# A change to a kernel

A Trainium2 kernel in raw Bass. Each change is traced through the code before it is run; then its result is given, and at the end why.

## The inputs

From the reference program:

~~~python
D_MODEL = 1024
BATCH = 1
SEQ = 1024
DEPTH = 1
DEC_BATCH = 8
DEC_SEQ = 1
PAST_LEN = 2048
PAGE_SIZE = 128
RW_HEADS = 8
RW_HEAD = 64
RW_WIDTH = RW_HEADS * RW_HEAD
DECAY_LORA = 64
AAA_LORA = 64
GATE_LORA = 128
RW_COLS = 3 * RW_WIDTH + DECAY_LORA + AAA_LORA + GATE_LORA
RW_GN_EPS = 1e-5 * RW_HEAD * RW_HEAD
DA_HEADS = 4
DA_QK = 64
DA_V = 2 * DA_QK
DA_QK_WIDTH = 2 * DA_HEADS * DA_QK
DA_V_WIDTH = DA_HEADS * DA_V
DA_COLS = 2 * DA_QK_WIDTH + DA_V_WIDTH
GATE_COLS = 2 * D_MODEL
IN_COLS = RW_COLS + DA_COLS + GATE_COLS
D_FF = 128 * ((8 * D_MODEL // 3 + 127) // 128)
ROPE_THETA = 10000.0
Q_BLOCK = 128
NORM_EPS = 1e-6
F32 = jnp.float32
kernel_name = "rwkv7_diffattn_macaron_hybrid_step"
~~~

The reference program's inputs, by name, type and shape:

~~~text
x_prompt: float32 [1, 1024, 1024]
x_sample: float32 [8, 1, 1024]
cache_k: float32 [1, 160, 128, 8, 64]
cache_v: float32 [1, 160, 128, 4, 128]
state_wkv: float32 [1, 8, 8, 64, 64]
state_shift: float32 [1, 8, 1792]
page_table: int32 [8, 16]
ffn1_norm: float32 [1, 1024]
ffn1_up: float32 [1, 1024, 5632]
ffn1_down: float32 [1, 2816, 1024]
mix_norm: float32 [1, 1024]
w_in: float32 [1, 1024, 5376]
gate_bias: float32 [1, 2048]
rw_mu: float32 [1, 1792]
rw_w0: float32 [1, 512]
rw_w2: float32 [1, 64, 512]
rw_a0: float32 [1, 512]
rw_a2: float32 [1, 64, 512]
rw_g2: float32 [1, 128, 512]
rw_k_k: float32 [1, 512]
rw_k_a: float32 [1, 512]
rw_r_k: float32 [1, 8, 64]
rw_ln_w: float32 [1, 512]
rw_ln_b: float32 [1, 512]
da_lq1: float32 [1, 64]
da_lk1: float32 [1, 64]
da_lq2: float32 [1, 64]
da_lk2: float32 [1, 64]
da_subln: float32 [1, 512]
w_proj_a: float32 [1, 512, 1024]
w_proj_b: float32 [1, 512, 1024]
w_out: float32 [1, 1024, 1024]
ffn2_norm: float32 [1, 1024]
ffn2_up: float32 [1, 1024, 5632]
ffn2_down: float32 [1, 2816, 1024]
final_norm: float32 [1024]
~~~

## The kernel

This version passes the check below. Parts that the changes do not touch are left out, as marked.

~~~python
import concourse.bass as bass
from concourse import mybir
from concourse.alu_op_type import AluOpType as ALU
from contextlib import ExitStack
import math
import numpy as np
F32 = mybir.dt.float32
F32R = mybir.dt.float32r
I32 = mybir.dt.int32
ACT = mybir.ActivationFunctionType
AX = mybir.AxisListType.X
ds = bass.ds
P = 128
D = 1024
KT = D // P
NP = 1024
NS = 8
NT = NP + NS
NCH = 3
# ... lines 20 to 22 left out
FT = 22
GROUP = 8
RW = 512
RW_COLS = 3 * RW + 256
ZT = RW_COLS // P
HP = 4
QT0, VT0, GT0 = ZT, ZT + 2 * HP, ZT + 3 * HP
GT = 2 * KT
C = 128
NC = NP // C
# ... lines 33 to 39 left out
SCALE = 64 ** -0.5
LOGDECAY = -math.exp(-0.5)
LEVELS = 5
PRODUCTS = [("b11", 0), ("t1", 4), ("t2", 2), ("b21", 0), ("t3", 2), ("t4", 6), ("b22", 4)]
NPROD = len(PRODUCTS)
# ... lines 45 to 49 left out
BEGIN = (CONV, 0)
PRODUCTS_OF = tuple(NPROD * (FT - b) for b in BEGIN)
# ... lines 52 to 73 left out
CONST_AT = {}
# ... lines 75 to 78 left out
def shape_constants():
# ... lines 80 to 102 left out
    inv = (np.float32(10000.0) ** (-np.arange(32, dtype=np.float32) / np.float32(32))).astype(np.float32)
# ... lines 104 to 112 left out
SIDE = sorted([(1, 3, "rows", 0, 0), (1, 4, "rows", 1, 0), (2, 1, "self", 0, 0), (15, 3, "z_rows", 0, 0)]
# ... lines 114 to 116 left out
NSIDE = len(SIDE)
# ... lines 118 to 120 left out
LINES = [
    [("x_loaded0", 16), ("a11_in_one", 16 * (FT - CONV)), ("k_back", 16), ("a11_in", 16 * FT)], [("x_loaded1", 16), ("a12_in_one", 16 * (FT - CONV)), ("q_back", 16), ("a12_in", 16 * FT)],
    [("x_loaded2", 16), ("a21_in_one", 16 * (FT - CONV)), ("cum_back0", 16), ("a21_in", 16 * FT)],
    [("x_loaded3", 16), ("a22_in_one", 16 * (FT - CONV)), ("cum_back1", 16), ("a22_in", 16 * FT)], [("x_loaded4", 16), ("state_loaded", 16 * NS)],
    [("x_loaded5", 16), ("g2_loaded", 16)], [("x_loaded6", 16), ("gd_back", 16)], [("x_loaded7", 16), ("lora_loaded", 32)],
    [("g_stored0_one", 32 * 6), ("x_saved", 16 * KT), ("gate_saved0", 8 * GT), ("g_stored0", 16 * FT)],
    [("params_loaded2", 16 * len(PARAMS)), ("g_stored1_one", 32 * 6), ("gate_saved1", 8 * GT), ("g_stored1", 16 * FT)],
    [("g_stored2_one", 32 * 6), ("rotary_loaded", 16), ("v_stored", 32), ("g_stored2", 16 * FT)], [("x_spilled0_one", 16), ("q_saved", 16 * HP), ("kk_back", 16 * HP), ("x_spilled0", 64)],
    [("x_spilled1_one", 16), ("k_saved", 16 * HP), ("b_back", 16 * HP), ("x_spilled1", 64)], [("x_in0_one", 16), ("k_stored0", 16 * HP), ("kp_back", 16 * HP), ("x_in0", 16)],
    [("x_in1_one", 16), ("k_stored1", 16 * HP), ("r_back", 16 * HP), ("x_in1", 16)], [("p_in_one", 64), ("row_stored", 32), ("v_back", 16 * HP), ("p_in", 64)],
# ... lines 131 to 144 stand in the diff
    [("ps_read_one", 6 * (FT - CONV)), ("q_diag", NS), ("ck_akr", NC), ("ps_read", 6 * FT)],
    [("gate_ready_one", FT - CONV), ("wsam_made", HP), ("ck_arb", NC), ("gate_ready", 2 * FT)],
# ... lines 147 to 158 stand in the diff
    [("s_max_all", 1), ("ck_kt", NC), ("b11_ready", 4), ("t2_ready", 2)],
]
PRIMED = {
# ... lines 162 to 164 left out
class Events(dict):
    def __init__(self, nc, ctx):
        super().__init__()
        self.nc, self.ctx, self.base = nc, ctx, {}
        for line in LINES:
            shared, total = self.make(line[0][0]), 0
# ... lines 171 to 183 left out
    def at(self, name, n):
        return self[name], n + self.base.get(name, 0)
def build(nc, A):
    ctx = ExitStack()
    with ctx:
        ev = Events(nc, ctx)
# ... lines 190 to 192 left out
        def at(name, cols, offset=None, dt=F32):
            if offset is None:
                offset = place[0]
                place[0] = (place[0] + cols * 4 + 31) // 32 * 32
            return nc.alloc_sbuf_tensor_at(name, [P, cols], dt, offset=offset)
# ... lines 198 to 204 left out
        def cols(name, first, n):
            return at(name, n, arena + first * TILE)[:, :]
        T = at("tmp", 2 * NT)[:, :].rearrange("p (s n) -> p s n", n=NT)
        rstd = at("rstd", NT)[:, :]
        rmix = at("rstd_mix", NT)[:, :]
# ... lines 210 to 216 left out
        small = at("small", 64)[:, :]
# ... lines 218 to 228 left out
        def K(name, n=None):
            width = n or dict(CONST_COLS)[name]
            first = CONST_AT[name]
            if first >= CONST_AT[LOOP_CONSTS]:
                first -= CONST_AT[LOOP_CONSTS]
                return masks[:, first:first + width]
            return const[:, first:first + width]
# ... lines 236 to 245 left out
        Q = tiles("q_rot", 0, HP)
        Kr = tiles("k_rot", 4, HP)
        rot = tiles("rotary", 28, 2)
        Vtok = cols("v_tok", 24, 8 * 512).rearrange("p (t n) -> p t n", n=512)
        kst = [cols(f"k_out{s}", 39, 1024)[:, 512 * s:512 * s + 512].rearrange("p (t n) -> p t n", n=P) for s in range(2)]
        srows = cols("sample_rows", 36, 1024)
        kring = cols("key_ring", 30, 8 * 512).rearrange("p (g j n) -> p g j n", g=2, j=4)
        prod = cols("kq_prod", 28, 4 * 512)
        SC = cols("score_sums", 34, 1024)
        lw2 = cols("lora_w2a2", 35, 1024)[:, 0:512]
        Qdg = cols("q_diag", 35, 1024)[:, 512:1024]
# ... lines 257 to 259 left out
        fac = tiles("factor", 36, 1)[:, 0, :]
        ring = tiles("z_ring", 37, 2)
# ... lines 262 to 268 stand in the diff
        Wp = cols("s_weights", 35, 512)
        sm = rstd[:, 0:512]
        osum = rstd[:, 512:1024]
        smax, ssum, sexp = sm[:, 0:64], sm[:, 128:192], sm[:, 192:256]
        wself = sm[:, 256:288]
        qrow = [rstd[:, 512 * s:512 * s + 512] for s in range(2)]
        smaxp, vw = sm[:, 352:416], sm[:, 416:420]
# ... lines 276 to 359 left out
        PS = ctx.enter_context(nc.psum_tensor("ps", [P, 8, 512], F32))
        PSf = PS[:, :, :].rearrange("p a n -> p (a n)")
# ... lines 362 to 364 left out
        def ps4(bank, first=0, n=64):
# ... lines 366 to 428 left out
        def bc(a, n):
            return a.broadcast_to([a.shape[0], a.shape[1], n])
# ... lines 431 to 434 left out
        def over_both(a):
            return a.unsqueeze(1).unsqueeze(1).broadcast_to([a.shape[0], 2, HP, a.shape[1]])
        def heads8(a):
            return a.rearrange("p x h n -> p (x h) n")
        halves = (slice(0, 64), slice(64, 128))
# ... lines 440 to 442 left out
        def settle(eng):
            if eng is nc.scalar:
                nc.scalar.activation(idle[:, 0:1], idle[:, 1:2], ACT.Copy)
# ... lines 446 to 453 stand in the diff
            return PS[:, bank, :].rearrange("p (x h n) -> p x h n", x=2, h=HP)
        def two_banks(bank, first):
            return PS[:, bank:bank + 2, first:first + HP * 64].rearrange("p x (h n) -> p x h n", h=HP)
        T1_PS, DX_PS, DY_PS, U_PS = [by_head(b) for b in (0, 1, 2, 7)]
        R_PS, LO_PS, L_PS, ABA_PS = [two_banks(b, n) for b, n in ((3, 0), (3, 256), (5, 0), (5, 256))]
        AKA_PS, AKR_PS, ABR_PS = [PS[:, b:b + 2, :].rearrange("p x (h n) -> p x h n", h=HP) for b in (5, 3, 5)]
# ... lines 460 to 472 stand in the diff
        @block.sync
        def _(sp):
# ... lines 475 to 484 left out
            def quarter(m, name, slot, j, s, k):
                up = wsrc[("ffn1_up", "ffn2_up")[m]]
                sp.dma_start(slot, up[:, k:k + 4, (j + s * FT) * P:(j + s * FT + 1) * P]).then_inc(ev[of(m, name)], 16)
            def block_loads(m):
# ... lines 489 to 495 left out
                for j in range(j0 + 1, FT):
                    done, sums = (j - j0 - 1) * NPROD, (j - j0 - 1) * 4
                    sp.wait_ge(*ev.at(of(m, "op_low"), done + 2))
                    sp.wait_ge(*ev.at(of(m, "sum_made"), sums + 3))
                    quarter(m, "a21_in", A21, j, 1, 0)
                    sp.wait_ge(*ev.at(of(m, "op_low"), done + 3))
                    sp.wait_ge(*ev.at(of(m, "sum_made"), sums + 4))
# ... lines 503 to 508 left out
                for g, (f0, n) in enumerate(GROUPS2):
                    for i in range(KT // 2):
                        for s in range(2):
                            if g == 0 and i == 0:
                                sp.wait_ge(*ev.at(of(m, "op_low"), PRODUCTS_OF[m] - (1 if m == 1 and s == 0 else 0)))
# ... lines 514 to 546 left out
            sp.dma_start(Kr, k_save.rearrange("h p n -> p h n")).then_inc(ev["k_back"], 16)
            sp.dma_start(Q, q_save.rearrange("h p n -> p h n")).then_inc(ev["q_back"], 16)
# ... lines 549 to 558 left out
            sp.wait_ge(*ev.at("scores_done", STEPS))
# ... lines 560 to 596 left out
        def _(pool):
# ... lines 598 to 704 left out
            for half in range(2):
                pool.wait_ge(*ev.at(f"kv_moved{half}", 2 * HP))
                pool.dma_start(A["v_prompt"][0, 0, half * 512:half * 512 + 512].rearrange("(t p) h d -> p t (h d)", p=P),
                               Vtok[:, 4 * half:4 * half + 4, :]).then_inc(ev["v_stored"], 16)
            pool.wait_ge(*ev.at("side_moved", SIDE_AT["rows", 1, 0]))
# ... lines 710 to 720 left out
            for n in range(UNITS):
# ... lines 722 to 729 left out
                if n >= ZT:
                    pool.wait_ge(*ev.at(f"gate_made{s}", p - ZPAIRS + 1))
                    pool.dma_start(g_save[n - ZT], T[:, s, :]).then_inc(ev[f"gate_saved{s}"], 16)
# ... lines 733 to 745 left out
                if n == 16:
                    pool.wait_ge(*ev.at("side_moved", SIDE_AT["z_rows", 0, 0]))
# ... lines 748 to 757 left out
            pool.wait_ge(*ev.at("z_stored0", 16 * ring_before(ZT)))
            pool.wait_ge(*ev.at("z_stored1", 16 * ring_before(ZT + 1)))
# ... lines 760 to 778 left out
            def bonus_products(c):
                cols = slice(c * C, NT if c == NC - 1 else (c + 1) * C)
                if c == NC - 1:
                    pool.wait_ge(*ev.at("rows_saved", 160))
                nc.gpsimd.tensor_tensor(Kf[:, :, cols], Rf[:, :, cols], Kf[:, :, cols], ALU.mult).then_inc(ev["ck_rk"], 1)
# ... lines 784 to 798 left out
                mask(c, 1)
            for done in ("kk_back", "b_back", "kp_back", "r_back"):
# ... lines 801 to 807 stand in the diff
            queries(0)
            first_masks(0)
# ... lines 810 to 829 left out
            for j in range(NCH):
                b = third_of(j)
                pool.wait_ge(*ev.at("y_used", NCH + j + 1))
                nc.gpsimd.tensor_tensor(CUM[:, :, b], CUM[:, :, b], ybonus[:, :, b], ALU.add).then_inc(ev["y_added"], 1)
            pool.wait_ge(*ev.at("ya_split", NCH))
# ... lines 835 to 845 left out
            pool.wait_ge(*ev.at("yb_split", NCH))
# ... lines 847 to 867 left out
            pool.wait_ge(*ev.at("product_done", last + 1))
            pool.dma_start(X2[:, 0:4, :], x_save[0:4].rearrange("k p n -> p k n")).then_inc(ev["x_in0"], 16)
            pool.wait_ge(*ev.at("product_done", last + 2))
# ... lines 871 to 873 left out
            pool.wait_ge(*ev.at("product_done", last + 7))
# ... lines 875 to 879 left out
        def _(act):
# ... lines 881 to 1049 left out
            for u in range(3 * HP):
# ... lines 1051 to 1053 left out
                if u == 3:
                    act.wait_ge(*ev.at("lam_sums", 1))
                    sc.activation(small[:, 0:2], PS[:, 7, 0:2], ACT.Exp).then_inc(ev["lam_exp"], 1)
                if u > HP:
                    move_rows(u - HP - 1)
            def side_move(i, k, kind, a, j):
                act.wait_ge(*ev.at("side_made", i + 1))
                src, third = PS[:, 6 + i % 2, :], slice(j * CH, (j + 1) * CH)
                if kind == "rows":
                    sc.activation(srows[0:NS, 512 * a:512 * a + 512], src[0:NS], ACT.Copy).then_inc(ev["side_moved"], 1)
                if kind == "q":
                    if a >= 2:
                        act.wait_ge(*ev.at("k_used1", 2 * (a - 1)))
                    sc.activation(qrow[a % 2], src, ACT.Copy).then_inc(ev["side_moved"], 1)
                if kind == "self":
# ... lines 1069 to 1071 left out
                    last.then_inc(ev["side_moved"], 1)
                if kind == "z_rows":
                    act.wait_ge(*ev.at("z_stored0", 16 * ring_before(ZT)))
                    sc.activation(zrow[0:9 * ZT, :], src[0:9 * ZT, 0:P], ACT.Copy).then_inc(ev["side_moved"], 1)
                if kind == "w":
                    if a and j == 0:
                        act.wait_ge(*ev.at("cum_made", 2 * a))
                    sc.activation(run[:, third], src[:, 0:CH], ACT.Sigmoid, bias=param("rw_w0", a)).then_inc(ev["side_moved"], 1)
                if kind == "a":
                    if a and j == 0:
                        act.wait_ge(*ev.at("prep_stored", 4 * 16 * a))
                    sc.activation(bh[:, third], src[:, 0:CH], ACT.Sigmoid, bias=param("rw_a0", a)).then_inc(ev["side_moved"], 1)
                if kind == "kk":
                    sc.activation(kktok[:, 0:16], src[:, 0:16], ACT.Sqrt)
                    sc.activation(kktok[0:NS, 16:18], src[0:NS, 16:18], ACT.Sqrt).then_inc(ev["side_moved"], 1)
                if kind == "back":
                    now = slice(3 * j * P, 3 * j * P + 3 * P if j < 2 else NT)
                    sc.activation(fac[:, now], src[:, 0:now.stop - now.start], ACT.Copy).then_inc(ev["side_moved"], 1)
            def squares(h):
# ... lines 1091 to 1093 left out
                sc.activation(kkh, kf[:, h, :], ACT.Copy, scale=param("rw_k_k", h)).then_inc(ev["kk_scaled"], 1)
# ... lines 1095 to 1099 left out
                sc.activation(fac, kkh, ACT.Square).then_inc(ev["kk_sq"], 1)
# ... lines 1101 to 1104 left out
            def factors(h):
                act.wait_ge(*ev.at("kk_made", h + 1))
                act.wait_ge(*ev.at("side_moved", SIDE_AT["a", h, 2]))
# ... lines 1108 to 1135 left out
            sc.activation(wsam, wsam, ACT.Exp, scale=LOGDECAY).then_inc(ev["w_sample"], 1)
            sc.activation(span, span, ACT.Exp, scale=LOGDECAY).then_inc(ev["ck_span"], 1)
            def sample_exp():
                act.wait_ge(*ev.at("s_shifted", 2))
# ... lines 1140 to 1156 stand in the diff
                    act.wait_ge(*ev.at("cum_back1", 16))
                for h in range(HP):
                    last = sc.activation(Pb[:, h, :], CUMX[h][:, c, :], ACT.Exp, scale=LOGDECAY)
                last.then_inc(ev["ck_p"], 1)
                for h in range(HP):
                    last = sc.activation(Pinv[:, h, :], CUMX[h][:, c, 1:C + 1], ACT.Exp, scale=-LOGDECAY)
# ... lines 1163 to 1175 stand in the diff
                if step == STEPS - 2:
                    act.wait_ge(*ev.at("cum_back0", 16))
                    act.wait_ge(*ev.at("gate_saved0", 8 * GT))
                    act.wait_ge(*ev.at("gate_saved1", 8 * GT))
# ... lines 1180 to 1191 stand in the diff
                    if FILL_STEP[4 * b + 3] == step:
                        act.wait_ge(*ev.at("value_used", 4 * b + 4))
                        sc.activation(osum, PS[:, 7, :], ACT.Copy).then_inc(ev["osum_moved"], 1)
            def move(c, k, dst):
                act.wait_ge(*ev.at("ck_tok", 3 * c + k + 1))
                sc.activation(dst, TOK_PS[k], ACT.Copy).then_inc(ev["ck_tok_moved"], 1)
# ... lines 1198 to 1200 left out
            def solution(p, half):
                act.wait_ge(*ev.at("ck_u", 2 * p + half + 1))
                q = halves[half]
                sc.activation(heads8(Us)[q], heads8(U_PS)[q], ACT.Copy, scale=-1.0).then_inc(ev["ck_u_moved"], 1)
            act.wait_ge(*ev.at("o_sample", NS))
            sc.activation(osq_sample, Q[:, :, NP:NT], ACT.Square).then_inc(ev["o_sq"], 1)
# ... lines 1207 to 1209 left out
            sc.activation(rmix[:, NP:NT], PS[:, 3, P:P + NS], ACT.Copy, scale=1.0 / P).then_inc(ev["o_rows"], 1)
            for c in range(NC + 1):
# ... lines 1212 to 1214 left out
                if c:
                    act.wait_ge(*ev.at("ck_r", p + 1))
                    sc.activation(Rs, R_PS, ACT.Copy).then_inc(ev["ck_r_moved"], 1)
                    if c == NC:
                        act.wait_ge(*ev.at("y_sample_in", 1))
                        sc.activation(Bf[:, :, NP:NT], CUM[:, :, NP:NT], ACT.Square).then_inc(ev["y_sample_sq"], 1)
                    solution(p, 0)
                if c < NC:
                    t1_move(c, 1)
                    act.wait_ge(*ev.at("ck_lo", c + 1))
                    sc.activation(LO[halves[0]], LO_PS[halves[0]], ACT.Copy).then_inc(ev["ck_lo_moved"], 1)
# ... lines 1226 to 1229 left out
                if c:
                    act.wait_ge(*ev.at("ck_y", p + 1))
                    sc.activation(CUM[:, :, p * C:(p + 1) * C], Y_PS, ACT.Copy)
                    sc.activation(Bf[:, :, p * C:(p + 1) * C], Y_PS, ACT.Square).then_inc(ev["ck_y_out"], 1)
# ... lines 1234 to 1242 left out
            sc.activation(Rf[:, 0, :], Rf[:, 0, :], ACT.Sqrt).then_inc(ev["y_root"], 1)
            act.wait_ge(*ev.at("o_inverse", 2 * HP))
            sc.activation(rmix, rmix, ACT.Sqrt).then_inc(ev["o_root"], 1)
            split(0, AT_MERGE)
            for j in range(NCH):
                b = third_of(j)
                act.wait_ge(*ev.at("y_used", 2 * NCH + j + 1))
                sc.activation(YA[0][:, :, b], CUM[:, :, b], ACT.Copy).then_inc(ev["ya_high"], 1)
# ... lines 1251 to 1264 left out
            def turned_halves(k):
                act.wait_ge(*ev.at("d_made", k + 1))
                sc.activation(X[:, k, :], X[:, k, :], ACT.Copy, scale=norm2(k)).then_inc(ev["x_scaled2"], 1)
                act.wait_ge(*ev.at("x_scaled2", k + 1))
                sc.activation(T1x[:, 0, 0, k, :], X[:, k, 0:HALF], ACT.Copy).then_inc(ev["t1_high"], 1)
            def square(k):
                if k >= 3:
                    act.wait_ge(*ev.at("sq_added", KT - 1 + k - 2))
                sc.activation(T[:, k % 2, :] if k else rstd, X[:, k, :], ACT.Square).then_inc(ev["sq_made"], 1)
            def lower_high(k):
                sc.activation(B2x[:, :, 0, k - 4, :], halved(X[:, k, :]), ACT.Copy, scale=norm2(k)).then_inc(ev["b2_high"], 1)
# ... lines 1276 to 1309 left out
        def _(dve):
            ev.prime(dve, "vector")
            v = nc.vector
            def in_turn(instruction):
                dve.drain()
# ... lines 1315 to 1520 left out
                    in_turn(v.tensor_copy(vsam[:, h, :], T[:, s, NP:NT]).then_inc(ev["vsam_made"], 1))
# ... lines 1522 to 1545 left out
            def decay_sums(h):
# ... lines 1547 to 1550 left out
                    done = v.tensor_tensor_scan(now, K("ones", C if 0 < c < NC else MID), now, 0.0, ALU.mult, ALU.add)
# ... lines 1552 to 1565 left out
                in_turn(v.tensor_tensor(cumx[:, :, 1:MID + 1], r3[:, :, 0:MID], bc(mid, MID), ALU.subtract).then_inc(ev["cum_made"], 1))
            def inverse_norms(h):
                dve.wait_ge(*ev.at("side_moved", SIDE_AT["kk", h, 0]))
                in_turn(v.tensor_scalar(kktok, kktok, 1e-12, None, ALU.max))
                in_turn(v.reciprocal(kktok, kktok).then_inc(ev["norm_inverse"], 1))
            def unit_keys(h):
                dve.wait_ge(*ev.at("side_moved", SIDE_AT["back", h, 2]))
# ... lines 1573 to 1575 left out
            for n in range(UNITS):
# ... lines 1577 to 1582 left out
                in_turn(v.tensor_tensor(ch3(z), dense[s], ch3(rmix), ALU.mult).then_inc(ev[f"psum_free{s}"], 1))
                if n < ZT:
# ... lines 1585 to 1591 left out
                    in_turn(v.tensor_copy(zlast[:, :, m:m + 1], z[:, NP - 1:NT].unsqueeze(2)).then_inc(ev["z_last"], 1))
# ... lines 1593 to 1617 left out
            def sample_softmax(piece):
                if piece == 0:
                    dve.wait_ge(*ev.at("s_max_all", 1))
                    dve.wait_ge(*ev.at("side_moved", SIDE_AT["self", 0, 0]))
                    in_turn(v.tensor_tensor(smax, smax, sself, ALU.max))
                    in_turn(v.tensor_tensor(VIEW_SC, VIEW_SC, pages(smax), ALU.subtract).then_inc(ev["s_shifted"], 1))
                    in_turn(v.tensor_tensor(sself, sself, smax, ALU.subtract).then_inc(ev["s_shifted"], 1))
                if piece == 1:
                    dve.wait_ge(*ev.at("s_exp", 2))
                    in_turn(v.tensor_reduce(smx, SC.rearrange("p (b g m) -> p b m g", b=NS, g=PAGES), AX, ALU.add)\
                        .then_inc(ev["s_sum_part"], 1))
                if piece == 2:
                    dve.wait_ge(*ev.at("s_sum", 1))
                    in_turn(v.tensor_tensor(ssum, sexp, PS[:, 7, 0:64], ALU.add))
                    in_turn(v.memset(PS[:, 7, :], 0.0))
                    in_turn(v.tensor_tensor(strip_sum, K("ident_stack")[:, 0:HP], K("ident_stack")[:, 32:32 + HP], ALU.add))
                    in_turn(v.reciprocal(ssum, ssum))
                    odd = ssum.rearrange("p (n a) -> p a n", a=2)[:, 1]
                    in_turn(v.tensor_scalar(odd, odd, small[:, 3:4], None, ALU.mult))
                    in_turn(v.tensor_tensor(VIEW_SC, VIEW_SC, pages(ssum), ALU.mult))
                    in_turn(v.tensor_tensor(sexp, sexp, ssum, ALU.mult))
                    two = SC.rearrange("p (n a) -> p a n", a=2)
                    in_turn(v.tensor_tensor(Wp, two[:, 0], two[:, 1], ALU.subtract).then_inc(ev["s_weights"], 1))
                    two = sexp.rearrange("p (n a) -> p a n", a=2)
                    in_turn(v.tensor_tensor(wself, two[:, 0], two[:, 1], ALU.subtract).then_inc(ev["s_weights"], 1))
                    dve.wait_ge(*ev.at("s_weights", 2))
            def sample_out(b):
                in_turn(v.tensor_tensor(vw.unsqueeze(2), vsam[:, :, b:b + 1],
                                wself.rearrange("p (b h) -> p h b", b=NS)[:, :, b:b + 1], ALU.mult))
                dve.wait_ge(*ev.at("osum_trans", b + 1))
# ... lines 1648 to 1665 stand in the diff
                dve.wait_ge(*ev.at("o_rows", qi + 1))
                in_turn(v.tensor_scalar(rmix[:, b], rmix[:, b], 0.0, EPS, ALU.max, ALU.add))
# ... lines 1668 to 1694 stand in the diff
            dve.wait_ge(*ev.at("value_used", 4 * NS))
            in_turn(v.memset(Ss[0], 0.0).then_inc(ev["ck_s"], 1))
            dve.wait_ge(*ev.at("ck_span", 1))
            dve.wait_ge(*ev.at("masks_loaded", 16))
            def wide(name):
                return K(name).unsqueeze(1).broadcast_to([P, 2 * HP, C])
            def blocks(c):
                x = heads8(Xs[c % 2])
                dve.wait_ge(*ev.at("ck_blocks", c + 1))
                if c:
                    dve.wait_ge(*ev.at("ck_mask", level(c - 1, LEVELS - 1)))
# ... lines 1706 to 1708 left out
            def level_sums(c, l):
                x, y = heads8(Xs[c % 2]), heads8(Ys[c % 2])
                if l < LEVELS - 1:
                    dve.wait_ge(*ev.at("ck_dx", c * (LEVELS - 1) + l + 1))
# ... lines 1713 to 1721 left out
            def next_state(p):
# ... lines 1723 to 1725 left out
                in_turn(v.tensor_tensor(new, new, bc(span[:, :, p:p + 1], 64), ALU.mult).then_inc(ev["ck_s"], 1))
# ... lines 1727 to 1731 left out
            def centred_values(c):
                dve.wait_ge(*ev.at("ck_tok_moved", 3 * c + 1))
# ... lines 1734 to 1745 left out
            def token_rows(p):
                cols = slice(p * C, NT if p == NC - 1 else (p + 1) * C)
# ... lines 1748 to 1750 left out
                in_turn(v.tensor_copy(Rf[:, 1, cols], PS[:, 7, n:2 * n]).then_inc(ev["ck_rows_in"], 1))
                in_turn(v.reciprocal(Rf[:, 0, cols], Rf[:, 0, cols]).then_inc(ev["y_inverse"], 1))
            ROW_OF = [0, 0, 1, 2, 2, 3, 3, 4, 4]
            def state_step(k):
                h, part = divmod(k, 9)
                S, n = St[:, h], 5 * h + ROW_OF[part]
                row = rowring[:, n % 2].rearrange("p j b -> p b j")
                if part in (0, 2, 3, 5, 7):
                    dve.wait_ge(*ev.at(f"row_back{n % 2}", 32 * (n // 2 + 1)))
                if part == 0:
                    in_turn(v.tensor_tensor(stm, S, row, ALU.mult).then_inc(ev["row_used"], 1))
                if part == 1:
                    in_turn(v.tensor_reduce(sa, stm, AX, ALU.add))
                if part == 2:
                    in_turn(v.tensor_tensor(S, S, row, ALU.mult).then_inc(ev["row_used"], 1))
                if part == 3:
                    in_turn(v.tensor_tensor(stm, sa.unsqueeze(2).broadcast_to([P, NS, 64]), row, ALU.mult).then_inc(ev["row_used"], 1))
# ... lines 1768 to 1774 left out
                if part == 7:
                    in_turn(v.tensor_tensor(stm, S, row, ALU.mult).then_inc(ev["row_used"], 1))
# ... lines 1777 to 1852 left out
            for j in range(NCH):
                b, scale = third_of(j), spread_at(3 * NCH + j)
# ... lines 1855 to 1960 left out
        def _(pe):
# ... lines 1962 to 2124 left out
            def turn_rows(i):
# ... lines 2126 to 2129 left out
                for half in range(2):
# ... lines 2131 to 2136 left out
                    last.then_inc(ev["kv_trans"], 1)
            for u in range(3 * HP):
# ... lines 2139 to 2142 left out
                if u == 2:
                    pe.wait_ge(*ev.at("lam_prod", 1))
                    mm(PS[:, 7, 0:1], K("top_ones"), small[:, 2:3], start=True, stop=True)
                    mm(PS[:, 7, 1:2], K("bottom_ones"), small[:, 2:3], start=True, stop=True).then_inc(ev["lam_sums"], 1)
# ... lines 2147 to 2150 left out
            heads = const[:, CONST_AT["top_ones"]:CONST_AT["top_ones"] + 2 * P].rearrange("p (a n) -> p a n", a=2)[:, :, 0]
            def side_piece(i, k, kind, a, j):
                if i >= 2:
                    pe.wait_ge(*ev.at("side_moved", i - 1))
# ... lines 2155 to 2157 left out
                if kind == "rows":
                    pe.wait_ge(*ev.at("vsam_made" if a else "ksam_made", HP if a else 1))
# ... lines 2160 to 2168 left out
                if kind == "z_rows":
                    pe.wait_ge(*ev.at("z_last", ZT))
# ... lines 2171 to 2191 left out
                last.then_inc(ev["side_made"], 1)
# ... lines 2193 to 2196 left out
            pe.wait_ge(*ev.at("side_moved", NSIDE))
# ... lines 2198 to 2201 left out
            def sample_sums():
                pe.wait_ge(*ev.at("s_sum_part", 1))
                pe.wait_ge(*ev.at("k_used1", 4 * NS // 2))
                mm(PS[:, 7, 0:64], K("ones"), smaxp, start=True, stop=True).then_inc(ev["s_sum"], 1)
# ... lines 2206 to 2217 left out
            def turn_sums(b):
                pe.wait_ge(*ev.at("osum_moved", b + 1))
                for h in range(HP):
# ... lines 2221 to 2261 stand in the diff
                        weight_values(k)
                for b in range(NS):
                    if FILL_STEP[4 * b + 3] == step - 1:
                        turn_sums(b)
# ... lines 2266 to 2274 stand in the diff
                    if FILL_STEP[f] == step and (step >= FIRST or f % 4 == 0):
                        weight_values(f)
            pe.wait_ge(*ev.at("v_back", 16 * HP))
            SQUARES = [(0, 0), (1, 1), (0, 1), (1, 0)]
            def blocks(c):
# ... lines 2280 to 2282 left out
                if c:
                    pe.wait_ge(*ev.at("ck_aka", c))
# ... lines 2285 to 2292 left out
                last.then_inc(ev["ck_blocks"], 1)
            def lower_products(c, l):
# ... lines 2295 to 2298 left out
                else:
                    pe.wait_ge(*ev.at("ck_x_level", c * (LEVELS - 1) + l))
# ... lines 2301 to 2305 left out
            def level_products(c, l):
# ... lines 2307 to 2312 left out
                if l < LEVELS - 1:
# ... lines 2314 to 2317 left out
                    last.then_inc(ev["ck_dx"], 1)
# ... lines 2319 to 2328 left out
            def turn(c, k, src):
                for h in range(HP):
                    last = nc.tensor.transpose(TOK_PS[k][:, h], src[:, h], K("ident"))
                last.then_inc(ev["ck_tok"], 1)
            def right_side(p):
                art, old = ar[p % 2], Ss[p % 2]
                pe.wait_ge(*ev.at("ck_tok_moved", 3 * p + 3))
                pe.wait_ge(*ev.at("ck_aka", p + 1))
# ... lines 2337 to 2377 left out
            def token_rows(p):
                cols = slice(p * C, NT if p == NC - 1 else (p + 1) * C)
                n = cols.stop - cols.start
# ... lines 2381 to 2384 left out
                for h in range(HP):
                    mm(PS[32 * h:32 * h + 2, 7, 0:n], row_scale, Bf[:, h, cols], start=True, stop=True)
                for h in range(HP):
                    last = mm(PS[32 * h:32 * h + 2, 7, n:2 * n], row_bonus[:, h], Kf[:, h, cols], start=True, stop=True)
# ... lines 2389 to 2395 stand in the diff
            last.then_inc(ev["o_sums"], 1)
            for c in range(NC + 1):
# ... lines 2398 to 2409 left out
                if c:
                    pe.wait_ge(*ev.at("ck_r_moved", p + 1))
                    pe.wait_ge(*ev.at("ck_y_level", level(p, LEVELS - 1)))
# ... lines 2413 to 2429 left out
                if run_level:
                    if c == 0:
                        pe.wait_ge(*ev.at("o_rows", 2 * HP))
# ... lines 2433 to 2468 left out
                pe.wait_ge(*ev.at("ck_tok_moved", 3 * c + 1))
# ... lines 2470 to 2597 left out
~~~

## The check

Each version is built for the chip and then run in the instruction-level simulator with its race detector on. The run must end, and the outputs must be finite and agree with the reference within bounds. A version can fail by a data race, a semaphore race, a deadlock, NaN or inf, wrong values, a read of memory that it has not written, or a refusal by the build. The simulator fills memory that was never written with NaN and refuses most reads of bytes that still belong to an earlier tile. The race detector takes semaphore waits and drains, with what follows from them, as order. Queue order serves between TensorE's matmuls and transposes, except in the row-tile case below; on another engine it does not order a compute instruction's write after an earlier compute instruction's read, whatever the distance. It also counts as data races, when nothing orders them, two engines on one PSUM bank and 32-partition quadrant, reads included; two matmuls from different row tiles of one tiling mode into one bank and quadrant; and two Pool instructions in which different Q7 cores both read or both write the same 16 partitions, the cores being counted from each operand's start partition. A wait on an engine's compute instruction covers its earlier compute instructions. Most reads of SBUF or PSUM bytes last written under another tensor's name are refused, padding included.

## Change 1, to the kernel above

~~~diff
--- before.py
+++ after.py
@@ -131,14 +131,14 @@
     [("pages_loaded", 16), ("kept_in_one", 32), ("masks_loaded", 16), ("x_back", 32)], [("l_in_one", 64), ("z_rows_stored", 32), ("wkv_stored", 16), ("l_in", 64)],
     [("state_stored", 16 * NS)],
     [("x_moved0", 9), ("kv_moved0", 8), ("probs_made", 64), ("ck_t1_moved", NC * LEVELS)],
-    [("x_moved1", 9), ("kv_moved1", 8), ("w_moved", 32), ("y_root", 1)],
-    [("x_high", 9), ("side_moved", NSIDE), ("o_moved", 32), ("ck_tok_moved", 24), ("ya_high", NCH)],
+    [("x_moved1", 9), ("kv_moved1", 8), ("w_moved", 27), ("y_root", 1)],
+    [("x_high", 9), ("side_moved", NSIDE), ("o_moved", 27), ("ck_tok_moved", 24), ("ya_high", NCH)],
     [("x_squared", 9), ("lam_exp", 1), ("z_act", 2), ("s_exp", 2), ("osum_moved", NS), ("ck_r_moved", NC), ("yb_high", NCH)],
     [("rstd_moved", 3), ("kk_scaled", HP), ("o_sq", 1), ("ck_u_moved", 2 * NC), ("merge_high", KT)],
     [("t_high_one", 11), ("kk_sq", HP), ("ck_y_out", NC), ("y_moved1", 4)], [("op_high_one", PRODUCTS_OF[0]), ("ck_lo_moved", NC), ("o_root", 1), ("op_high", NPROD * FT)],
     [("tok_clear", 1), ("par_moved", 2), ("x_scaled", 9), ("rope_done", 8), ("z_place", ZT), ("neg_max", 64),
      ("ck_lt", NC), ("yb_full", NCH), ("merge_full", KT), ("y_moved0", 5)],
-    [("x_low", 9), ("vsam_made", HP), ("z_last", ZT), ("w_ready", 32), ("ck_aka", NC), ("yb_split", NCH),
+    [("x_low", 9), ("vsam_made", HP), ("z_last", ZT), ("w_ready", 27), ("ck_aka", NC), ("yb_split", NCH),
      ("merged", KT)],
     [("op_low_one", PRODUCTS_OF[0]), ("ksam_made", 1), ("s_self_prod", 1), ("s_max_part", 1), ("s_shifted", 2), ("s_sum_part", 1),
      ("s_weights", 2), ("o_sample", NS), ("ck_x", NC), ("wkv_made", 1), ("op_low", NPROD * FT)],
@@ -147,12 +147,12 @@
     [("t_raw_one", 8), ("run_made", HP), ("ck_x_level", NC * (LEVELS - 1)), ("d_made", 4), ("t3_ready", 1)],
     [("kk_made", HP), ("ck_y_level", NC * LEVELS), ("ya_split", NCH), ("merge_a_free", KT)], [("t_low_one", 7), ("z_mixed", ZT), ("ck_r_full", NC), ("t23_made", 4)],
     [("norm_inverse", HP), ("ck_s", NC + 1), ("t4_made", 4)],
-    [("x_trans", 18), ("kv_trans", 16), ("scores_done", 32), ("ck_blocks", NC), ("y_trans", 9)],
+    [("x_trans", 18), ("kv_trans", 16), ("scores_done", 27), ("ck_blocks", NC), ("y_trans", 9)],
     [("par_trans", 2), ("rstd_rows", 2), ("lam_sums", 1), ("s_sum", 1),
      ("o_sums", 1), ("ck_dy", NC * LEVELS), ("wkv_trans", 1), ("y_parts", 4 * NCH), ("tok_summed", 1)],
-    [("product_done_one", PRODUCTS_OF[0]), ("side_made", NSIDE), ("w_trans_lo", 32), ("ck_tok", 24), ("product_done", NPROD * FT)],
+    [("product_done_one", PRODUCTS_OF[0]), ("side_made", NSIDE), ("w_trans_lo", 27), ("ck_tok", 24), ("product_done", NPROD * FT)],
     [("w_trans_hi", 16), ("ck_t1", NC * LEVELS), ("b11_high", 4), ("t3_high", 1)],
-    [("o_done", 32), ("ck_dx", NC * (LEVELS - 1)), ("merge_a", KT)],
+    [("o_done", 27), ("ck_dx", NC * (LEVELS - 1)), ("merge_a", KT)],
     [("value_used", 32), ("ck_r", NC), ("t1_high", 4), ("t4_high", 1)], [("osum_trans", NS), ("ck_u", 16), ("b2_high", 4)],
     [("sum_made_one", 4 * (FT - CONV)), ("z_diff", ZT), ("ck_mask", NC * LEVELS), ("sum_made", 4 * FT)], [("d_made_one", 4), ("b_made", HP), ("ck_at", NC), ("x_scaled2", 4)],
     [("kp_made", HP), ("ck_bt", NC), ("t2_high", 2)],
@@ -262,7 +262,7 @@
         zrow = cols("z_rows", 37, P)
         cum = tiles("cum_head", 39, 1)[:, 0, :]
         pr = tiles("probs", 8, 4)[:, :, 0:NP].rearrange("p (s m) n -> p s m n", m=2)
-        osq = cols("o_squares", 35, 1024)[:, 512:512 + P]
+        osq = cols("o_squares", 35, 1024)[:, 512:1024]
         osq_sample = cols("o_squares_sample", 35, 1024)[:, 512 + P:512 + P + HP * NS].rearrange("p (h b) -> p h b", h=HP)
         vring = at("value_ring", 8 * 512, base)[:, :].rearrange("p (g j n) -> p g j n", g=2, j=4)
         wT = [at(f"w_trans{s}", NP, base + (4 + s) * KT * P * 4)[:, :] for s in range(2)]
@@ -446,8 +446,19 @@
             else:
                 nc.gpsimd.tensor_tensor(idle[:, 2:3], idle[:, 1:2], idle[:, 1:2], ALU.add)
             eng.drain()
-        STEPS = 8 * HP
-        FILL_STEP = [s for s in range(HP, STEPS - 2) for _ in range(2 if s in (17, 19, 22, 25, 26, 28) else 1)]
+        BATCHES = [(0, range(0, 4)), (1, range(0, 2)), (1, range(2, 4))] + [(q, range(h, h + 1)) for q in range(2, 8) for h in range(HP)]
+        STEPS = len(BATCHES)
+        FIRST = 3 + 2 * HP
+        FILL_STEP = [s for s in range(3, STEPS - 2) for _ in range(2 if s in (9, 11, 13, 14, 15, 18, 19, 20, 23, 24) else 1)]
+        def heads_to(step):
+            return sum(len(BATCHES[n][1]) for n in range(step))
+        def opens_block(step):
+            return step > 0 and BATCHES[step][1][0] == 0
+        def softmax_columns(step):
+            n, at = 2 * len(BATCHES[step][1]), step % 2
+            if n == 2:
+                return [small[:, a:a + 2] for a in (16 + 4 * at, 18 + 4 * at, 28 + 2 * at, 24 + 2 * at)]
+            return [sm[:, a:a + n] for a in range(424 + 32 * at, 456 + 32 * at, 8)]
         def level(c, l):
             return c * LEVELS + l + 1
         def by_head(bank):
@@ -460,13 +471,13 @@
         heads = const[:, CONST_AT["top_ones"]:CONST_AT["top_ones"] + 2 * P].rearrange("p (a n) -> p a n", a=2)[:, :, 0]
         TOK_PS = [ps4(7, 0, C), ps4(7, 0, C), ps4(3, 0, C)]
         DS_PS, Y_PS = ps4(3), ps4(4, 0, C)
-        FIRST = 4 * HP
         def value_slot(f):
             if f % 3 == 2:
                 return T.rearrange("p s n -> p (s n)")[:, 0:4 * 512].rearrange("p (j n) -> p j n", j=4)
             return vring[:, f % 3]
-        def score_at(step, m):
-            return m * 512 + step % 2 * 1024 if step < FIRST else m * 1024
+        def score_at(step, m, i=0):
+            heads = len(BATCHES[step][1])
+            return (m * heads + i) * (512 // heads) + step % 2 * 1024 if step < FIRST else m * 1024
         VIEW_SC = SC.rearrange("p (b g m) -> p b g m", b=NS, g=PAGES)
         VIEW_W = Wp.rearrange("p (b g h) -> p b g h", b=NS, g=PAGES)
         block = ctx.enter_context(nc.Block())
@@ -801,7 +812,7 @@
                 pool.wait_ge(*ev.at(done, 16 * HP))
             pool.wait_ge(*ev.at("masks_loaded", 16))
             pool.wait_ge(*ev.at("w_trans_lo", STEPS - 1))
-            pool.wait_ge(*ev.at("w_trans_hi", STEPS - 1 - 4 * HP))
+            pool.wait_ge(*ev.at("w_trans_hi", STEPS - 1 - FIRST))
             pool.wait_ge(*ev.at("value_used", 4 * NS))
             gram_sides(0)
             keys(0)
@@ -1140,17 +1151,18 @@
                 sc.activation(SC, SC, ACT.Exp, scale=SCALE).then_inc(ev["s_exp"], 1)
                 sc.activation(sexp, sself, ACT.Exp, scale=SCALE).then_inc(ev["s_exp"], 1)
             def probs(step):
-                s, n = step % 2, (step // HP + 1) * P
+                s, (qi, group) = (step + 1) % 2, BATCHES[step]
+                n, (shift, total, _, _) = (qi + 1) * P, softmax_columns(step)
                 if step >= FIRST:
                     act.wait_ge(*ev.at("o_done", step - 1))
                 elif step >= 2:
                     act.wait_ge(*ev.at("w_trans_lo", step - 1))
                 for m in range(2):
-                    act.wait_ge(*ev.at("neg_max", 2 * step + m + 1))
-                    b = score_at(step, m)
-                    sc.activation(pr[:, s, m, 0:n], PSf[:, b:b + n], ACT.Exp,
-                                  bias=small[:, 16 + 4 * s + m:17 + 4 * s + m], scale=SCALE,
-                                  accum_out=small[:, 18 + 4 * s + m:19 + 4 * s + m]).then_inc(ev["probs_made"], 1)
+                    for i in range(len(group)):
+                        k, b = m * len(group) + i, score_at(step, m, i)
+                        act.wait_ge(*ev.at("neg_max", 2 * heads_to(step) + k + 1))
+                        sc.activation(pr[:, s, m, i * n:(i + 1) * n], PSf[:, b:b + n], ACT.Exp, bias=shift[:, k:k + 1], scale=SCALE,
+                                      accum_out=total[:, k:k + 1]).then_inc(ev["probs_made"], 1)
             def decays(c):
                 if c:
                     act.wait_ge(*ev.at("ck_rt", c))
@@ -1163,13 +1175,13 @@
                 last.then_inc(ev["ck_p"], 1)
             probs(0)
             for step in range(STEPS):
-                qi, s = step // HP, step % 2
+                s, (qi, group) = (step + 1) % 2, BATCHES[step]
                 if step + 1 < FIRST:
                     probs(step + 1)
                 act.wait_ge(*ev.at("w_trans_lo", step + 1))
                 if step >= FIRST:
                     act.wait_ge(*ev.at("w_trans_hi", step + 1 - FIRST))
-                n = (qi + 1) * P
+                n = (qi + 1) * P * len(group)
                 sc.activation(wT[s][:, 0:n], PSf[:, 4 * 512:4 * 512 + n], ACT.Copy).then_inc(ev["w_moved"], 1)
                 if FIRST <= step + 1 < STEPS:
                     probs(step + 1)
@@ -1180,12 +1192,14 @@
                     act.wait_ge(*ev.at("value_used", 4 * NS))
                     decays(0)
                 act.wait_ge(*ev.at("o_done", step + 1))
-                sc.activation(Q[:, step % HP, qi * P:(qi + 1) * P], PS[:, 6, 0:P], ACT.Copy)
-                if step and step % HP == 0:
-                    sc.activation(rmix[:, (qi - 1) * P:qi * P], PS[:, 6, P:2 * P], ACT.Copy, scale=1.0 / P).then_inc(ev["o_rows"], 1)
+                out = PS[:, 6, 0:len(group) * P]
+                sc.activation(Q[:, group[0]:group[-1] + 1, qi * P:(qi + 1) * P], out.rearrange("p (h n) -> p h n", n=P), ACT.Copy)
+                if opens_block(step):
+                    sums = PS[:, 5, 0:P] if qi < 3 else PS[:, 6, P:2 * P]
+                    sc.activation(rmix[:, (qi - 1) * P:qi * P], sums, ACT.Copy, scale=1.0 / P).then_inc(ev["o_rows"], 1)
                 if step == STEPS - 1:
                     sc.activation(rmix[0:96, qi * P:NP], PS[0:96, 6, P:2 * P], ACT.Copy, scale=1.0 / P)
-                sc.activation(osq, PS[:, 6, 0:P], ACT.Square).then_inc(ev["o_moved"], 1)
+                sc.activation(osq[:, 0:len(group) * P], out, ACT.Square).then_inc(ev["o_moved"], 1)
                 if step == 0:
                     sample_exp()
                 for b in range(NS):
@@ -1648,18 +1662,18 @@
                 in_turn(v.tensor_tensor(Q[:, :, NP + b:NP + b + 1], PS[:, 7, 0:HP].unsqueeze(2), vw.unsqueeze(2), ALU.add)\
                     .then_inc(ev["o_sample"], 1))
             def maxima(step):
-                qi, s = step // HP, step % 2
-                n = (qi + 1) * P
+                qi, group = BATCHES[step]
+                n, both, (shift, _, _, tops) = (qi + 1) * P, 2 * len(group), softmax_columns(step)
                 dve.wait_ge(*ev.at("scores_done", step + 1))
-                for a, k in ((0, 2),) if qi < 4 else ((0, 1), (1, 1)):
+                for a, k in ((0, both),) if step < FIRST else ((0, 1), (1, 1)):
                     b = score_at(step, 0)
-                    scores = PSf[:, b:b + 1024].rearrange("p (m n) -> p m n", m=2)[:, :, 0:n] if step < FIRST else \
+                    scores = PSf[:, b:b + 1024].rearrange("p (m n) -> p m n", m=both)[:, :, 0:n] if step < FIRST else \
                         PSf[:, 0:2048].rearrange("p (m n) -> p m n", m=2)[:, a:a + k, 0:n]
                     diag = scores[:, :, qi * P:n]
                     in_turn(v.tensor_tensor(diag, diag, K("causal").unsqueeze(1).broadcast_to([P, k, P]), ALU.add))
-                    top = small[:, 24 + 2 * s + a:24 + 2 * s + a + k]
+                    top = tops[:, a:a + k]
                     in_turn(v.tensor_reduce(top, scores, AX, ALU.max))
-                    in_turn(v.tensor_scalar(small[:, 16 + 4 * s + a:16 + 4 * s + a + k], top, -SCALE, None, ALU.mult)
+                    in_turn(v.tensor_scalar(shift[:, a:a + k], top, -SCALE, None, ALU.mult)
                             .then_inc(ev["neg_max"], k))
             def o_inverse(qi):
                 b = slice(qi * P, (qi + 1) * P if qi < 7 else NT)
@@ -1668,27 +1682,33 @@
                 in_turn(v.reciprocal(rmix[:, b], rmix[:, b]).then_inc(ev["o_inverse"], 1))
             maxima(0)
             maxima(1)
+            sample_softmax(0)
             for step in range(STEPS):
-                qi, s = step // HP, step % 2
-                n = (qi + 1) * P
-                dve.wait_ge(*ev.at("probs_made", 2 * step + 2))
-                inv = small[:, 28 + 2 * s:30 + 2 * s]
-                in_turn(v.reciprocal(inv, small[:, 18 + 4 * s:20 + 4 * s]))
-                in_turn(v.tensor_tensor(inv[:, 1:2], inv[:, 1:2], small[:, 3:4], ALU.mult))
-                p2 = pr[:, s, 1, 0:n]
-                in_turn(v.tensor_scalar(p2, p2, inv[:, 1:2], None, ALU.mult))
-                p1 = pr[:, s, 0, 0:n]
-                in_turn(v.scalar_tensor_tensor(p1, p1, inv[:, 0:1], p2, ALU.mult, ALU.subtract).then_inc(ev["w_ready"], 1))
+                s, (qi, group) = (step + 1) % 2, BATCHES[step]
+                k, n, (_, total, inv, _) = len(group), (qi + 1) * P, softmax_columns(step)
+                dve.wait_ge(*ev.at("probs_made", 2 * heads_to(step + 1)))
+                in_turn(v.reciprocal(inv, total))
+                in_turn(v.tensor_scalar(inv[:, k:2 * k], inv[:, k:2 * k], small[:, 3:4], None, ALU.mult))
+                if k > 1:
+                    p1, p2 = [pr[:, s, m, 0:k * n].rearrange("p (h n) -> p h n", h=k) for m in range(2)]
+                    for m, p in ((1, p2), (0, p1)):
+                        in_turn(v.tensor_tensor(p, p, bc(inv[:, m * k:(m + 1) * k].unsqueeze(2), n), ALU.mult))
+                    in_turn(v.tensor_tensor(p1, p1, p2, ALU.subtract).then_inc(ev["w_ready"], 1))
+                else:
+                    p2 = pr[:, s, 1, 0:n]
+                    in_turn(v.tensor_scalar(p2, p2, inv[:, 1:2], None, ALU.mult))
+                    p1 = pr[:, s, 0, 0:n]
+                    in_turn(v.scalar_tensor_tensor(p1, p1, inv[:, 0:1], p2, ALU.mult, ALU.subtract).then_inc(ev["w_ready"], 1))
                 if step + 2 < FIRST:
                     maxima(step + 2)
                 if FIRST <= step + 1 < STEPS:
                     maxima(step + 1)
-                if step < 3:
+                if 0 < step < 3:
                     sample_softmax(step)
                 for b in range(NS):
                     if FILL_STEP[4 * b + 3] == step - 1:
                         sample_out(b)
-                if qi and step % HP == 1:
+                if opens_block(step - 1):
                     o_inverse(qi - 1)
             dve.wait_ge(*ev.at("gate_saved0", 8 * GT))
             dve.wait_ge(*ev.at("gate_saved1", 8 * GT))
@@ -2221,41 +2241,43 @@
                     last = mm(PS[:, 7, h:h + 1], osum[:, h * P:(h + 1) * P], strip_sum[:, h:h + 1], start=True, stop=True)
                 last.then_inc(ev["osum_trans"], 1)
             def scores(step):
-                qi, h = step // HP, step % HP
+                qi, group = BATCHES[step]
                 n = (qi + 1) * P
                 if step >= FIRST:
-                    pe.wait_ge(*ev.at("probs_made", 2 * step))
+                    pe.wait_ge(*ev.at("probs_made", 2 * heads_to(step)))
                 elif step >= 2:
-                    pe.wait_ge(*ev.at("probs_made", 2 * step - 2))
-                for m in range(2):
-                    q = halves[m]
-                    for j in range(0, n, 512):
-                        w = min(512, n - j)
-                        b = score_at(step, m) + j
-                        last = mm(PSf[:, b:b + w], Q[q, h, qi * P:n], Kr[q, h, j:j + w],
-                                  start=True, stop=True)
+                    pe.wait_ge(*ev.at("probs_made", 2 * heads_to(step - 1)))
+                for i, h in enumerate(group):
+                    for m in range(2):
+                        q = halves[m]
+                        for j in range(0, n, 512):
+                            w = min(512, n - j)
+                            b = score_at(step, m, i) + j
+                            last = mm(PSf[:, b:b + w], Q[q, h, qi * P:n], Kr[q, h, j:j + w],
+                                      start=True, stop=True)
                 last.then_inc(ev["scores_done"], 1)
-            def square_sum(step, bank, at):
-                row = 32 * (step % HP)
-                return mm(PS[row:row + 1, bank, at:at + P], K("ones")[:, 0:1], osq, start=True, stop=True)
+            def square_sums(step, bank, at):
+                for i, h in enumerate(BATCHES[step][1]):
+                    mm(PS[32 * h:32 * h + 1, bank, at:at + P], K("ones")[:, 0:1], osq[:, i * P:(i + 1) * P], start=True, stop=True)
             scores(0)
             scores(1)
-            for step in range(8 * HP):
-                qi, h, s = step // HP, step % HP, step % 2
+            for step in range(STEPS):
+                s, (qi, group) = (step + 1) % 2, BATCHES[step]
+                blocks_of = [(i, t) for i in range(len(group)) for t in range(qi + 1)]
                 if step + 2 < FIRST:
                     scores(step + 2)
-                if FIRST <= step + 1 < 8 * HP:
+                if FIRST <= step + 1 < STEPS:
                     scores(step + 1)
                 if step == 2:
                     sample_sums()
                 pe.wait_ge(*ev.at("w_ready", step + 1))
                 pe.wait_ge(*ev.at("w_moved", step))
-                for t in range(qi + 1):
+                for t in range(len(blocks_of)):
                     last = nc.tensor.transpose(PS[:, 4 + t // 4, (t % 4) * P:(t % 4 + 1) * P],
                                                pr[:, s, 0, t * P:(t + 1) * P], K("ident"))
-                    if t == min(3, qi):
+                    if t == min(3, len(blocks_of) - 1):
                         last.then_inc(ev["w_trans_lo"], 1)
-                    elif t == qi:
+                    elif t == len(blocks_of) - 1:
                         last.then_inc(ev["w_trans_hi"], 1)
                 for k in range(4 * NS):
                     if FILL_STEP[k] == step < FIRST and k % 4:
@@ -2266,9 +2288,13 @@
                 pe.wait_ge(*ev.at("w_moved", step + 1))
                 if step:
                     pe.wait_ge(*ev.at("o_moved", step))
-                    square_sum(step - 1, 6, P)
-                for t in range(qi + 1):
-                    last = mm(PS[:, 6, 0:P], Vtok[:, t, h * P:(h + 1) * P], wT[s][:, t * P:(t + 1) * P],
+                    if BATCHES[step - 1][0] < 2:
+                        square_sums(step - 1, 5, 0)
+                    else:
+                        square_sums(step - 1, 6, P)
+                for n, (i, t) in enumerate(blocks_of):
+                    h = group[i]
+                    last = mm(PS[:, 6, i * P:(i + 1) * P], Vtok[:, t, h * P:(h + 1) * P], wT[s][:, n * P:(n + 1) * P],
                               start=(t == 0), stop=(t == qi))
                 last.then_inc(ev["o_done"], 1)
                 for f in range(4 * NS):
@@ -2389,7 +2415,7 @@
                 last.then_inc(ev["ck_rows"], 1)
             pe.wait_ge(*ev.at("o_moved", STEPS))
             blocks(0)
-            square_sum(STEPS - 1, 3, 0)
+            square_sums(STEPS - 1, 3, 0)
             pe.wait_ge(*ev.at("o_sq", 1))
             for h in range(HP):
                 last = mm(PS[32 * h:32 * h + 1, 3, P:P + NS], K("ones")[:, 0:1], osq_sample[:, h, :], start=True, stop=True)
~~~

### Trace

1. Hunks in order.
- LINES: `w_moved`, `o_moved`, `w_ready`, `scores_done`, `w_trans_lo`, `o_done` go from 32 to 27.
- `osq` grows from 128 to 512 columns of tile 35.
- BATCHES is new, as are `heads_to`, `opens_block` and `softmax_columns` (columns of `small` or of `sm`); STEPS, FIRST and FILL_STEP are redefined. `score_at` gains `i`.
- The Pool wait on `w_trans_hi` uses FIRST.
- ScalarE `probs`, the `wT` copy and the output moves work per group; `rmix` sums come from bank 5 or bank 6.
- VectorE `maxima` and the weights work per group; `o_inverse` is called once per query block, by `opens_block`; `sample_softmax(0)` moves before the loop.
- TensorE `scores`, `square_sums`, transposes and value products work per group.
- The final `square_sums` goes to bank 3.

2. Counts. BATCHES has 1 + 2 + 24 = 27 entries, so STEPS = 27. Step 0 is q0 with four heads, steps 1 and 2 are q1 with two heads each, and step 3 is q2 head 0. FIRST = 11 is q4 head 0. Six per-step semaphores reach 27. Heads total 4+2+2+24 = 32, so `probs_made` and `neg_max` still reach 64. `w_trans_hi` fires only with more than four blocks. Step 0 has 4, step 1 has 2×2 = 4, steps 7 to 10 have 4, and steps 11 to 26 have 5 to 8. That gives 16, the declared total. The Pool waits become 26 and 15, both meaning step 25.

3. FILL_STEP covers steps 3 to 24, 22 steps plus 10 doubled, which is 32 entries. f3 falls at 6, f7 at 9, f11 at 12, f15 at 14, f19 at 17, f23 at 19, f27 at 22, f31 at 24. `turn_sums` then runs at 7, 10, 13, 15, 18, 20, 23, 25. Could the next group's first product precede it in bank 7? f4 is at 7, f8 at 10, f12 at 13, f16 at 15, f20 at 18, f24 at 20, f28 at 23. Each has `f % 4 == 0` or step >= FIRST, so it is issued at the step's end, after `turn_sums`. The interior of `weight_values` is left out. ScalarE at step 25 waits `value_used` 32, which step 24 supplies.

4. Score placement. Step 0: `(m*4+i)*128` gives m=0 in bank 0 and m=1 in bank 1. Step 1: `(m*2+i)*256 + 1024` gives banks 2 and 3, with n=256. Step 3: 1024 and 1536, n=384. Do the 64-row tiles of m=0 and m=1 meet in one bank? Before FIRST m separates exactly at 512 columns; from FIRST on, m=0 holds banks 0–1 and m=1 banks 2–3. When the assignment changes at step 11, `probs_made` 2*heads_to(11) has first drained every earlier reader and, through them, the earlier matmuls.

5. Reuse of score banks: `scores(2)` waits `probs_made` 2*heads_to(1) = 8, all of step 0. `scores(10)` waits for everything through step 8, the last user of banks 0–1. `maxima` views 1024 columns as m=8, 4 or 2, matching `score_at`. The increment k=8 at step 0 satisfies ScalarE's waits 1 to 8; step 1 waits 9 to 12.

6. Softmax columns. Order returned is shift, total, inverse, top, and all three unpackings agree. For n=2 the four places in `small` are 16, 18, 28, 24 (+4 or +2), disjoint. For wider groups they are `sm` 424..456 for even steps and 456..488 for odd, each field up to eight wide. The printed `sm` names end at 420; the places of `strip_sum`, `smx` and `sself` are left out. Reuse at step 2 of step 0's columns: `maxima(2)` follows the `probs_made` 8 wait, so ScalarE has read the shift. ScalarE's new totals wait on `neg_max` from `maxima(2)`, after the reciprocal drained.

7. `sm` aliases `qrow[0]`. Could `maxima(0)` overwrite it under a reader? The readers and the key-score code are left out. The printed loop contains no `s_max_part`, so VectorE issues it before `maxima(0)`, and that maximum depends on the finished key scores. No printed line shows an unordered reader.

8. Weights. `pr` is filled at `i*n`, 4×128 or 2×256 columns of 1024. `total[:, m*len+i]` matches `inv[:, m*k:(m+1)*k]`, broadcast to [P,k,n]. The second half is scaled by `small[:, 3:4]`, then p1 − p2, the same formula. Slot parity is `(step+1) % 2` on ScalarE, VectorE and TensorE alike. Step 26 uses slot 1 and step 25 slot 0, so the tail's last occupied slot is the old one. `probs(2)` waits `w_trans_lo` 1, the reader of slot 1 at step 0.

9. Transposes and values. The flat index of the pair (i, t) in `blocks_of` addresses `pr` at i*(qi+1)*P + t*P and `wT` likewise. Step 1: four blocks into bank 4, ScalarE copies 256×2 = 512. Value products: i=0 accumulates t=0,1 at columns 0:128, then i=1 starts at 128:256. The PSUM page of the Trainium skill says a start clears the bank's written bits, not its data; groups run one after the other, so no open sum is lost.

10. Bank 5 as the new home of the squares. TensorE step 1 writes rows 0, 32, 64, 96 from step 0, before the matmul that raises `o_done` 2; ScalarE step 1 (qi=1 < 3) then reads it. TensorE step 2 writes rows 0, 32 only after `o_moved` 2, which follows that read. Step 3 adds rows 64, 96 and ScalarE at step 3 reads q1. Step 4 onward uses bank 6 columns P:2P, where outputs are 128 wide again; ScalarE step 7 (qi=3) reads bank 6. Bank 5's transposes start at step 11, long after. Does another engine still read bank 5 at step 1? TensorE has by then waited `w_ready` 2 and `o_moved` 1, which cover all earlier VectorE and ScalarE instructions.

11. The bank 5 read takes all 128 partitions, so rows other than the four must have been written before. Earlier writers are in left-out lines; unused rows are clamped by `max 0, + EPS`, so finite leftovers do no harm. No printed line shows NaN there.

12. `osq` to column 1024 overlaps `osq_sample` (640..672) and `q_diag`. `osq_sample` is written after the loop, and the last wide `osq` read is step 3; the final read covers only columns 512:640, so the other name's bytes are not read. `q_diag` already gave way over 512:640; its TensorE readers precede `o_done` 1, on which ScalarE's write waits. Overwrite at step k follows `o_done` k+1, after the reading `square_sums(k-1)`.

13. Moved `sample_softmax`. VectorE waits `s_max_all` before the loop; Pool's producer is left out, with no printed dependence on the loop. `sample_exp` at ScalarE step 0 gets `s_shifted` 2; piece 1 at VectorE step 1 gets `s_exp`. TensorE step 2 gets `s_sum_part` before needing `w_ready` 3, and piece 2 at VectorE step 2 gets `s_sum`. No cycle forms. The weights precede f0 at step 3.

14. Tail. `o_inverse` runs at steps 2, 4, 8, ..., 24 for blocks 0 to 6, and `o_rows` rises at ScalarE steps 1, 3, 7, ..., 23. Step 26 reads rows 0:96 of q7; head 3 goes to bank 3 row 96. `cum_back0` at ScalarE step 25 follows `probs(26)` in order, and `scores(26)` is issued at TensorE step 25, so nothing blocks.

15. Weighing: no printed line yields a fault. The riskiest new access is the bank 5 sum read beside the next squares, closed by `pe.wait_ge(*ev.at("o_moved", step))`. Residual doubt lies with the unseen users of `sm` 424..488 and with Pool before `s_max_all`. The forecast is a pass.

Verdict before the run: it passes the check (chance of passing: 82 in 100).

### Result

The version passed the check. It also gave the right result on a Trainium2 chip.

## Why change 1 passed

A near version failed with a data race:

~~~text
PsumBankConflict: PSUM bank conflict (core 0): Activation READ(ps) and the earlier PE WRITE(ps) both use PSUM bank 5, partitions 0-31, and nothing orders them: the earlier instruction is PE instruction #8737 and engine Activation is only synchronized with PE instructions through #8736.
Prior Instruction I-23877 :  PE Matmult out=[dt.float32@ps_set+2560:[[4096, 128], [1, 128]]] in=[dt.float32@const_58_set:[[832, 128], [1, 128]], dt.float32@probs_101_set+2576:[[4128, 128], [1, 128]]] start_tensor_calc=True stop_tensor_calc=True is_transpose=True tile_size=(128, 128) tile_position=(0, 0)  update:S[s_w_trans_hi]++1
[cut]
~~~

From that version to this one:

~~~diff
--- before.py
+++ after.py
@@ -450,5 +450,5 @@
         STEPS = len(BATCHES)
         FIRST = 3 + 2 * HP
-        FILL_STEP = [s for s in range(3, STEPS - 2) for _ in range(2 if s in (12, 13, 14, 16, 17, 19, 20, 21, 22, 23) else 1)]
+        FILL_STEP = [s for s in range(3, STEPS - 2) for _ in range(2 if s in (9, 11, 13, 14, 15, 18, 19, 20, 23, 24) else 1)]
         def heads_to(step):
             return sum(len(BATCHES[n][1]) for n in range(step))
@@ -1152,5 +1152,5 @@
                 sc.activation(sexp, sself, ACT.Exp, scale=SCALE).then_inc(ev["s_exp"], 1)
             def probs(step):
-                s, (qi, group) = step % 2, BATCHES[step]
+                s, (qi, group) = (step + 1) % 2, BATCHES[step]
                 n, (shift, total, _, _) = (qi + 1) * P, softmax_columns(step)
                 if step >= FIRST:
@@ -1176,5 +1176,5 @@
             probs(0)
             for step in range(STEPS):
-                s, (qi, group) = step % 2, BATCHES[step]
+                s, (qi, group) = (step + 1) % 2, BATCHES[step]
                 if step + 1 < FIRST:
                     probs(step + 1)
@@ -1685,5 +1685,5 @@
             sample_softmax(0)
             for step in range(STEPS):
-                s, (qi, group) = step % 2, BATCHES[step]
+                s, (qi, group) = (step + 1) % 2, BATCHES[step]
                 k, n, (_, total, inv, _) = len(group), (qi + 1) * P, softmax_columns(step)
                 dve.wait_ge(*ev.at("probs_made", 2 * heads_to(step + 1)))
@@ -2263,5 +2263,5 @@
             scores(1)
             for step in range(STEPS):
-                s, (qi, group) = step % 2, BATCHES[step]
+                s, (qi, group) = (step + 1) % 2, BATCHES[step]
                 blocks_of = [(i, t) for i in range(len(group)) for t in range(qi + 1)]
                 if step + 2 < FIRST:
@@ -2278,5 +2278,5 @@
                     if t == min(3, len(blocks_of) - 1):
                         last.then_inc(ev["w_trans_lo"], 1)
-                    elif t == qi:
+                    elif t == len(blocks_of) - 1:
                         last.then_inc(ev["w_trans_hi"], 1)
                 for k in range(4 * NS):
~~~

The easiest place to break was the pairing of `w_trans_hi` with the `wT` copy, which reads banks 4 and 5 from step 11. ScalarE waits `w_trans_hi` for step + 1 - FIRST, so step 11 needs 1; the signal must come only from steps with more than four blocks. `elif t == len(blocks_of) - 1` ensures that: steps 0 to 2 and 7 to 10 have four blocks and 3 to 6 three, so the first branch takes the last one. Steps 11 to 26 give 16.

The near version had `elif t == qi`. Step 0 has qi 0 and four blocks, so t = 0 raised the semaphore; steps 1 and 2 raised it at t = 1. Three early counts let ScalarE pass its wait too soon. The message fits: the prior transpose writes element 2560, the start of bank 5, from probs offset 2576 (2064 + 512: slot 1, block 4) and carries `w_trans_hi`, while ScalarE is ordered only through #8736. The reader is cut; likely it is the `wT` copy at step 11.

Sharing of one bank and 32-partition quadrant between engines with no order is a fault by the message and the PSUM page alike. Before the change `t == qi` was safe: a step had qi + 1 blocks, and `t == min(3, qi)` caught qi below 4. The other differing lines were not run apart.

The trace in hindsight. The forecast was right. Step 2 decided it: `w_trans_hi` fires only with more than four blocks, 16 times from steps 11 to 26. It gave the count without quoting the `elif` that makes it so, and step 15 named the bank 5 square sums as the riskiest access instead; the near version broke in bank 5, but through the transposes. Steps 3, 6, 7, 11, 12 and 13 rested partly on left-out lines: the inside of `weight_values`, the other users of `sm`, the key scores, earlier writers of bank 5, the readers of `q_diag`, and the producer of `s_max_all`. The result settles these for the checker, and the chip run gave right values.

To carry over. When one step comes to cover several heads, recheck every increment chosen by a block index: count its firings over the short first steps, and compare with the first wait that relies on it.
